# A change to a kernel

A Trainium2 kernel in raw Bass. Each change is traced through the code before it is run; then its result is given, and at the end why.

## The inputs

From the reference program:

~~~python
D_MODEL = 2048
BATCH = 1
SEQ = 256
DEPTH = 2
CTX_LEN = 256
GRID_W = 64
N_EVEN = (DEPTH + 1) // 2
N_ODD = DEPTH // 2
ADA_CHUNKS = 6
NORM_EPS = 1e-6
A_WIDTH = D_MODEL // 2
A_HEAD_DIM = 64
A_HEADS = A_WIDTH // (2 * A_HEAD_DIM)
ROPE_BASE = 10000.0
Q_BLOCK = 128
B_WIDTH = D_MODEL - A_WIDTH
B_HEAD_DIM = 64
B_HEADS = B_WIDTH // B_HEAD_DIM
DECAY_LORA = 64
ICLR_LORA = 64
GATE_LORA = 160
GN_EPS = 64e-5
B_COLS = 3 * B_WIDTH + 2 * DECAY_LORA + 2 * ICLR_LORA + GATE_LORA
IN_COLS = 3 * A_WIDTH + B_COLS
CONV_WIDTH = 31
CONV_CH = D_MODEL
D_FF = 4 * D_MODEL
kernel_name = 'hybrid_diffattn_rwkv7_conformer_dit'
~~~

The reference program's inputs, by name, type and shape:

~~~text
x: float32 [1, 256, 2048]
c: float32 [1, 2048]
ctx: float32 [1, 256, 2048]
c_ctx: float32 [2048]
ada_w: float32 [2, 2048, 12288]
ada_b: float32 [2, 12288]
norm1_g: float32 [2, 2048]
norm2_g: float32 [2, 2048]
mlp_w1: float32 [2, 2048, 8192]
mlp_w2: float32 [2, 8192, 2048]
mix_in_w: float32 [1, 2048, 6560]
mix_out_w: float32 [1, 2048, 2048]
q_norm_g: float32 [1, 64]
k_norm_g: float32 [1, 64]
lambda_q1: float32 [1, 64]
lambda_k1: float32 [1, 64]
lambda_q2: float32 [1, 64]
lambda_k2: float32 [1, 64]
subln_g: float32 [1, 128]
shift_mu: float32 [1, 3488]
decay_w0: float32 [1, 2, 1024]
decay_up: float32 [1, 2, 64, 1024]
iclr_a0: float32 [1, 2, 1024]
iclr_up: float32 [1, 2, 64, 1024]
gate_up: float32 [1, 160, 1024]
k_k: float32 [1, 1024]
k_a: float32 [1, 1024]
r_k: float32 [1, 16, 64]
gn_w: float32 [1, 1024]
gn_b: float32 [1, 1024]
conv_pw1_w: float32 [1, 2048, 4096]
conv_pw1_b: float32 [1, 4096]
conv_dw_w: float32 [1, 31, 2048]
conv_dw_b: float32 [1, 2048]
conv_ln_g: float32 [1, 2048]
conv_ln_b: float32 [1, 2048]
conv_pw2_w: float32 [1, 2048, 2048]
conv_pw2_b: float32 [1, 2048]
~~~

## The kernel

This version passes the check below. Parts that the changes do not touch are left out, as marked.

~~~python
from contextlib import ExitStack
import itertools
import numpy as np
import concourse.bass as bass
from concourse import mybir
ALU = mybir.AluOpType
ACT = mybir.ActivationFunctionType
F32 = mybir.dt.float32
F32R = mybir.dt.float32r
AX_X = mybir.AxisListType.X
P = 128
D = 2048
KT = D // P
SEQ = 256
TOK = 512
# ... lines 16 to 20 left out
HEADS = 8
HD = 64
# ... lines 23 to 28 left out
TAPS = 31
# ... lines 30 to 73 left out
class Steps:
    def __init__(self, eng, sem):
        self.eng, self.sem, self.base, self.n = eng, sem, 0, 0
    def inc(self, ins):
        ins.then_inc(self.sem, 1)
        self.n += 1
    def wait(self):
        self.eng.wait_ge(self.sem, self.base + self.n)
    def link(self, ins):
        self.inc(ins)
        self.wait()
# ... lines 85 to 96 left out
(C_MR, C_MK, C_MV, C_A0, C_A1, C_KK, C_KA, C_RK, C_GW, C_GB) = range(10)
C_HR, C_OR, C_OKA = 10, 13, 16
# ... lines 99 to 109 left out
class Pass:
    def __init__(self, reg, off):
        self.reg, self.off = reg, off
    def n(self, per, c=0):
        return self.reg * per + (self.off * per + c)
    def ds(self, n, first=0):
        return bass.ds(self.reg * n + (self.off * n + first), n)
    def next(self):
        return Pass(self.reg, self.off + 1)
    def last(self):
        return Pass(self.reg, self.off - 1)
# ... lines 121 to 128 left out
        sb("blk", P, P)
        sb("table", P, HEADS, C_N)
        sb("cur", P, C_N)
# ... lines 132 to 144 left out
        sb("t12", P, 2, TOK)
        sb("a", P, 2, TOK)
        sb("kd", P, 2, TOK)
        sb("lw", P, 2, 4, P)
# ... lines 149 to 190 left out
def build_trunk(nc, a, out):
    with ExitStack() as top:
        def sb(stack, name, shape, dt=F32):
            return stack.enter_context(nc.sbuf_tensor(name, shape, dt))
        def sem(name):
            return top.enter_context(nc.semaphore(name))
# ... lines 197 to 199 left out
        ps = top.enter_context(nc.psum_tensor("ps", [P, 8, NB], F32))
# ... lines 201 to 207 left out
        part = line[:, 2:4, :]
# ... lines 209 to 211 left out
        ident = sb(top, "ident_t", [P, P])
# ... lines 213 to 222 left out
        epsc = sb(top, "epsc", [P, 2])
# ... lines 224 to 253 left out
        rw, at = rwkv_memory(nc)
# ... lines 255 to 288 left out
        dve_s, act_s = sem("dve_steps"), sem("act_steps")
# ... lines 290 to 298 left out
        def send(sp, src, n, before, between=None):
# ... lines 300 to 349 left out
        def pe_product(pe, m, groups, before_chunk=None, bank_free=None):
            for c in range(NCH):
# ... lines 352 to 355 left out
                for g, (stationary, wc, x_hi, x_lo, dst, opens) in enumerate(groups):
                    if c == 0 and bank_free:
                        bank_free(g)
                    for kk in range(CHUNK):
                        k = c * CHUNK + kk
                        first, last = k == 0, k == KT - 1
# ... lines 362 to 387 left out
        def pe_transposes(pe, n0, src, tiles):
            per = NB // (tiles * P)
            for i in range(KT // per):
# ... lines 391 to 393 left out
                for j in range(per):
                    for t in range(tiles):
                        k = i * per + j
                        o = (j * tiles + t) * P
                        tr = pe.transpose(ps[:, n % 4, o:o + P], src[:, t, k * P:(k + 1) * P], ident[:, :])
                tr.then_inc(tr_ps, 1)
        def pe_first_turns(pe, k0, k1):
            for k in range(k0, k1):
                if k >= 4:
                    pe.wait_ge(xt_ok, k - 3)
                for t in range(4):
                    tr = pe.transpose(ps[:, k % 4, t * P:(t + 1) * P], xn4[:, t, k * P:(k + 1) * P], ident[:, :])
                tr.then_inc(tr_ps, 1)
# ... lines 407 to 410 left out
        def dve_first_columns(dve, steps, p):
            dve.wait_ge(col_ps, 2 * p + 2)
            for st in range(2):
                for o in (4 * p, 16 + 4 * p):
                    ins = nc.vector.tensor_tensor(mcol[:, 32 * st + o:32 * st + o + 4], ps[:, 6, COLS + 32 * st + o:COLS + 32 * st + o + 4],
# ... lines 416 to 419 left out
            steps.wait()
# ... lines 421 to 424 left out
            steps.wait()
# ... lines 426 to 466 left out
        def act_deviation(act, steps, q):
            squares_at[q] = steps.base + steps.n
            act.wait_ge(norm_sum, q)
            nc.scalar.activation(small[:, 4:6], small[:, 0:2], ACT.Sqrt, scale=1.0 / D, bias=epsc[:, 0:1]).then_inc(norm_std, 1)
# ... lines 471 to 506 left out
        def act_stats(act, q, x, xn, tiles):
# ... lines 508 to 511 left out
            nc.scalar.activation(small[:, 4:4 + tiles], small[:, 0:tiles], ACT.Sqrt, scale=1.0 / D,
                                 bias=epsc[:, 0:1]).then_inc(norm_std, 1)
# ... lines 514 to 532 left out
        def gate_bias(pool, l, c):
            pool.dma_start(gate[:, :], a["ada_b"][l:l + 1, c * D:(c + 1) * D].to_broadcast([P, D])).then_inc(gate_in, 16)
        def gate_part(pool, n, l, c, g):
# ... lines 536 to 538 left out
            pool.dma_start(gate[:, :], mod_d[l, g:g + 1, c * D:(c + 1) * D].to_broadcast([P, D]), accum_op=ALU.add).then_inc(gate_in, 16)
# ... lines 540 to 596 left out
        def piece_step(dve, n):
            b, k = divmod(n, KT)
            acc, scale = macc[b % 3], s32[:, k, 0:1]
            dve.wait_ge(piece_in[n % M_BUF], 16 * (n // M_BUF + 1))
            if k == 0:
                if b >= 3:
                    dve.wait_ge(mrow_ps, b - 2)
                nc.vector.tensor_scalar(acc, piece[n % M_BUF], scale, None, ALU.mult).then_inc(macc_ok, 1)
# ... lines 605 to 650 left out
        def turn_root(act, n):
# ... lines 652 to 654 left out
            nc.scalar.activation(turn_std, turn_ss, ACT.Sqrt, scale=1.0 / HD, bias=epsc[:, 0:1]).then_inc(at_std, 1)
# ... lines 656 to 660 left out
        def turn_rows(dve, steps, n):
# ... lines 662 to 681 left out
            steps.wait()
            steps.link(nc.vector.tensor_tensor(groups, groups, over(cos), ALU.mult))
            nc.vector.tensor_tensor(rows, rows, turn[:, :, :], ALU.add).then_inc(at_rp, 1)
        def turn_tables(dve, steps):
            dve.wait_ge(at_cst, 16 * 9)
            halves = lambda t, h: t.rearrange("p t (x h d) -> p t x h d", h=2, d=HD // 4)[:, :, :, h, :]
            for cos, sin, gain in ((cos_q, sin_q, gain_q), (cos_k, sin_k, gain_k)):
# ... lines 689 to 693 left out
                steps.wait()
        def lambda_sums(dve, steps):
# ... lines 696 to 699 left out
            steps.wait()
# ... lines 701 to 710 left out
        rws = {n: sem("rw_" + n) for n in (
            "cst", "cst2", "lora", "init", "in", "gin", "k", "sq", "nrm_ps", "nrm", "a_ps", "a", "z_ps", "lw",
            "cum_ps", "cum", "v", "prod", "tr_ps", "tr", "sc_ps", "sc", "mb", "mt_d", "mbt_ps", "mt_a", "z_lev", "zz", "off_ps", "off_a", "off_d", "th", "th1",
            "rh_ps", "rh", "u_ps", "u", "o_ps", "o", "st_ps", "sp", "epi_ps", "om", "sqo", "pr",
            "g_ps", "y", "bv", "khd")}
        ZB, MB, GB, NTB = [0, 3], [7, 4], [6, 2], [4, 7]
        NT_DVE = 2 * (LEVELS - 1)
        NS = 2 * LEVELS
        SCB = [7, 2, 6, 0, 1, 3, 4, 7, 2, 6, 1, 3, 4, 7, 2, 6]
        late_half = lambda d: slice((1 - d) * HB, (2 - d) * HB)
        own_half = lambda d: slice(d * HB, (d + 1) * HB)
        def pair_scores(b):
            return rw["scl"] if b else rw["scc"]
        TRB = [3, 6, 0, 1, 3]
# ... lines 725 to 730 stand in the diff
        LAT = [False, False, True, True]
        def bc(x, n):
            return x.rearrange("p d (o t) -> p d o t", o=1).to_broadcast([P, x.shape[1], n, x.shape[2]])
# ... lines 734 to 740 left out
        def rwkv_pool(pool, first):
            R = rw["rkv"]
            def load_inputs(x):
# ... lines 744 to 749 left out
                pool.dma_start(R[:, 0, 1, 1:SEQ + 1], rwkv_d[x.ds(P), SEQ:TOK]).then_inc(rws["in"], 16)
# ... lines 751 to 769 left out
        def act_lora_loads(act):
            for j, r0 in enumerate((WL0, AL0)):
                act.dma_start(lora_in[:, j, :, 1:SEQ + 1], rwkv_d[r0:r0 + P, :].rearrange("p (s t) -> p s t", s=2)).then_inc(rws["lora"], 16)
            act.dma_start(gate_rows[:, 0, 1:SEQ + 1], rwkv_d[GL0:GL0 + P, SEQ:TOK]).then_inc(rws["lora"], 16)
            act.dma_start(gate_rows[0:32, 1, 1:SEQ + 1], rwkv_d[GL0 + P:GL0 + GATE, SEQ:TOK]).then_inc(rws["lora"], 16)
        def act_lora_squash(act):
            W = rws
            act.wait_ge(W["init"], 1)
            nc.scalar.activation(rw["th"][:, 0, :], rw["t12"][:, 0, :], ACT.Tanh).then_inc(W["cst2"], 1)
# ... lines 779 to 781 left out
            nc.scalar.activation(rw["sg"][:, 0, :], rw["t12"][:, 1, 0:SEQ], ACT.Sigmoid).then_inc(W["cst2"], 1)
            nc.scalar.activation(rw["sg"][0:32, 1, :], rw["t12"][0:32, 1, SEQ:TOK], ACT.Sigmoid).then_inc(W["cst2"], 1)
# ... lines 784 to 791 left out
                    src = src.rearrange("p (l d n) -> p l d n", l=LEVELS, d=2)
                act.dma_start(dst, src).then_inc(rws["cst"], 16)
        def rwkv_act(act, steps, attention):
# ... lines 795 to 801 stand in the diff
                    nc.scalar.activation(rw["a"][:, d, :], ps[:, prep_bank(x, d), :], ACT.Sigmoid,
                                         bias=rw["cur"][:, C_A0 + d:C_A0 + d + 1]).then_inc(W["a"], 1)
            def decays(x):
                for d in range(2):
# ... lines 806 to 813 stand in the diff
                    act.wait_ge(W["cum_ps"], x.n(4, n + 1))
                    src = ps[:, prep_bank(x, 5 + n), 0:2 * (P + 1)].rearrange("p (t s) -> p t s", t=2)
                    nc.scalar.activation(rw["ep"][:, d, 2 * pr:2 * pr + 2, :], src, ACT.Exp, scale=-C_DECAY)
                    nc.scalar.activation(rw["en"][:, d, 2 * pr:2 * pr + 2, :], src, ACT.Exp, scale=C_DECAY).then_inc(W["cum"], 1)
            def turned(x):
                for n, dst in enumerate([rw["vt"][:, :, :], rw["kht"][:, 0, :, :], rw["bht"][:, 0, :, :],
                                         rw["kht"][:, 1, :, :], rw["bht"][:, 1, :, :]]):
# ... lines 821 to 831 stand in the diff
                    h = own_half(e)
                    ins = nc.scalar.activation(rw["zz"][h, b, :, :].rearrange("p (i c) s -> p i c s", c=2),
                                               pair_scores(b)[h, :, :, h].rearrange("p c i s -> p i c s"), ACT.Copy)
                ins.then_inc(W["zz"], 1)
            def corners(x, h):
                act.wait_ge(W["off_ps"], x.n(8, h + 1))
                nc.scalar.activation(rw["nt"][:, h, :, :], ps[:, NTB[h], 0:4 * HB].rearrange("p (c s) -> p c s", c=4), ACT.Copy,
                                     scale=-1.0).then_inc(W["off_a"], 1)
# ... lines 840 to 853 left out
            def corner_out(x, b):
                act.wait_ge(W["off_ps"], x.n(8, 6 + 2 * b))
# ... lines 856 to 862 stand in the diff
                    level_values(x, k)
                    if k >= NT_DVE - 2:
# ... lines 865 to 869 left out
            def scan(x, last):
                for c in range(4):
# ... lines 872 to 884 left out
                    elif c == 2:
                        if not last:
                            exponentials(x.next(), (0, 1))
                    else:
                        if not last:
                            exponentials(x.next(), (2, 3))
# ... lines 891 to 899 stand in the diff
                scan(x, last)
            p0 = Pass(0, 0)
            def norm_and_exponentials():
                key_norm(p0)
                exponentials(p0, range(4))
            attention(lambda: rates(p0), lambda: decays(p0), norm_and_exponentials)
# ... lines 906 to 913 left out
        def dve_tables(dve, steps):
            W, V = rws, nc.vector
            R, T, cur = rw["rkv"], rw["table"], rw["cur"]
# ... lines 917 to 921 left out
            steps.wait()
# ... lines 923 to 930 left out
            steps.wait()
# ... lines 932 to 936 left out
            steps.wait()
        def dve_lora(dve, steps, part):
            W, V = rws, nc.vector
            R, T, cur = rw["rkv"], rw["table"], rw["cur"]
# ... lines 941 to 946 left out
            if part == 0:
                dve.wait_ge(W["lora"], 64)
                shift(two(rw["t12"][:, 0, :]), lora_in[:, 0, :, :], two(kd0), cur[:, 0:1], cur[:, 4:5]).then_inc(W["init"], 1)
                dve.wait_ge(W["init"], 1)
            elif part == 1:
                steps.inc(shift(two(rw["al"][:, :]), lora_in[:, 1, :, :], two(kd0), cur[:, 1:2], cur[:, 5:6]))
                steps.wait()
            elif part == 2:
                steps.inc(shift(rw["t12"][:, 1, 0:SEQ], gate_rows[:, 0, :], kd0[:, 0:SEQ], cur[:, 2:3], cur[:, 6:7]))
                steps.wait()
            else:
                shift(rw["t12"][0:32, 1, SEQ:TOK], gate_rows[0:32, 1, :], kd0[0:32, 0:SEQ], cur[0:32, 3:4], cur[0:32, 7:8]).then_inc(W["init"], 1)
# ... lines 959 to 963 left out
        def rwkv_dve(dve, steps, attention):
            W = rws
            V = nc.vector
            R, T, cur = rw["rkv"], rw["table"], rw["cur"]
            two = lambda x: x.rearrange("p (s t) -> p s t", s=2)
            kd0 = rw["kd"][:, 0, :]
            t12 = rw["t12"]
# ... lines 971 to 979 left out
            def shift_half(dst, n):
                steps.wait()
                steps.inc(V.tensor_scalar(dst, dst, cur[:, C_HR + n:C_HR + n + 1], None, ALU.mult))
            def shift_mix(dst, src, tmp, n):
                steps.wait()
# ... lines 985 to 1003 left out
            def shift_value(x, part):
                if part == 0:
                    steps.wait()
                    shift_sum(two(kd1), R[:, 2, :, :])
                elif part == 1:
# ... lines 1009 to 1031 stand in the diff
                dve.wait_ge(W["cum"], x.n(4, 2 * d + 2))
                en = rw["en"][:, d, :, IN[d]:IN[d] + P]
                steps.inc(V.tensor_tensor(rw["kh"][:, d, :, :], four(rw["kd"][:, d, :]), en, ALU.mult))
                steps.wait()
                V.tensor_tensor(rw["bh"][:, d, :, :], four(rw["a"][:, d, :]), en, ALU.mult).then_inc(W["khd"], 1)
            def scaled_queries(x):
                for d in range(2):
                    ep = rw["ep"][:, d, :, :]
                    steps.inc(V.tensor_tensor(rw["kx"][:, d, :, 0, :], four(rw["kk"][:, :]), ep[:, :, EX[d]:EX[d] + P], ALU.mult))
                    if d == 1:
                        steps.wait()
                    ins = V.tensor_tensor(rw["kx"][:, d, 2:4, 1, :], two(rw["r"][:, :]), ep[:, 2:4, IN[d]:IN[d] + P], ALU.mult)
                    if d == 0:
                        steps.inc(ins)
                ins.then_inc(W["prod"], 1)
            def chunk_decays(x):
                for c in range(3):
                    for d in range(2):
                        ins = V.tensor_tensor(rw["pm"][:, d, c, 0:1], rw["ep"][:, d, SCAN[d][c], EN[d]:EN[d] + 1],
                                              rw["en"][:, d, SCAN[d][c + 1], ST[d]:ST[d] + 1], ALU.mult)
                        steps.inc(ins)
            def mask_scores(x, c):
                for inst in range(4):
# ... lines 1055 to 1057 left out
                    if LAT[c]:
                        ins = V.tensor_tensor(rw["scl"][:, c - 2, inst, :].rearrange("p (q t) -> p q t", q=4),
                                              ps[:, SCB[n], :].rearrange("p (q t) -> p q t", q=4), m, ALU.mult)
                    else:
                        ins = V.tensor_tensor(rw["scc"][:, c, inst, :].rearrange("p (q t) -> p q t", q=2),
# ... lines 1063 to 1077 left out
            def own_blocks(x, b):
                dve.wait_ge(W["z_lev"], x.n(NS, NS - 1 + b))
                h = own_half(1)
                V.tensor_copy(rw["tt"][h, 2 * b:2 * b + 2, :, h].rearrange("p c i s -> p i c s"),
                              ps[h, ZB[b], :].rearrange("p (i c s) -> p i c s", c=2, s=HB)).then_inc(W["off_d"], 1)
            def turned_blocks(x, b):
                dve.wait_ge(W["off_ps"], x.n(8, 4 + 3 * b))
                V.tensor_copy(rw["zt"][:, b, :, :], ps[:, MB[b], 0:4 * HB].rearrange("p (j s) -> p j s", s=HB)).then_inc(W["off_d"], 1)
            def corner_out(x, b):
                dve.wait_ge(W["off_ps"], x.n(8, 6 + 2 * b))
# ... lines 1088 to 1103 stand in the diff
            def with_bonus(x):
                steps.wait()
                dve.wait_ge(W["bv"], x.n(1, 1))
                steps.inc(V.tensor_tensor(t12[:, 0, 0:SEQ], t12[:, 0, 0:SEQ], rw["bv"][:, :], ALU.add))
            def gated(x):
                steps.wait()
                dve.wait_ge(W["g_ps"], x.n(1, 2))
                V.tensor_tensor(yT[:, x.ds(1, HEADS), :], t12[:, 0:1, 0:SEQ], ps[:, EPI:EPI + 1, 0:SEQ], ALU.mult).then_inc(W["y"], 1)
            def bonus_sum(x):
                steps.inc(V.tensor_copy(rw["gn"][:, :], cur[:, C_GW:C_GB + 1]))
                steps.inc(V.tensor_tensor(t12[:, 1, 0:SEQ], rw["kd"][:, 0, SEQ:TOK], rw["kd"][:, 1, SEQ:TOK], ALU.add))
            def bonus_product(x):
                steps.wait()
# ... lines 1117 to 1143 stand in the diff
                    elif k == 7:
                        bonus_product(x)
                    elif k == 8:
                        chunk_decays(x)
                    elif k == 9:
# ... lines 1149 to 1167 left out
            def scan(x, last):
                for c in range(4):
                    dve.wait_ge(W["u_ps"], x.n(4, c + 1))
                    V.tensor_tensor(rw["u"][:, :, :], ps[:, 6, 0:4 * HD].rearrange("p (t s) -> p t s", t=4), rw["rh"][:, :, :],
# ... lines 1172 to 1179 stand in the diff
                    if c:
                        steps.link(V.tensor_tensor(new, src, old, ALU.add))
                        src = new
# ... lines 1183 to 1187 left out
                        corner_out(x, 1)
                    if c == 0 and not last:
                        dve.wait_ge(W["bv"], x.n(1, 1))
# ... lines 1191 to 1200 stand in the diff
            def outputs(x):
                dve.wait_ge(W["o_ps"], x.n(2, 2))
                steps.link(V.tensor_tensor(rw["o"][:, P:SEQ], ps[:, 2, 0:P], rw["o"][:, P:SEQ], ALU.add))
                V.tensor_tensor(rw["o"][:, 0:P], ps[:, 2, P:SEQ], rw["o"][:, 0:P], ALU.add).then_inc(W["o"], 1)
            def body(x, first, last):
# ... lines 1206 to 1217 stand in the diff
                    current(p0)
# ... lines 1219 to 1228 stand in the diff
            scaled_keys(p0, 0)
            scaled_keys(p0, 1)
            scaled_queries(p0)
            body(p0, True, False)
            for i in range(1, HEADS - 1):
# ... lines 1234 to 1241 stand in the diff
            gated(p7)
        def rwkv_pe(pe, attention):
            W = rws
            R = rw
            half = lambda h: slice(h * HD, (h + 1) * HD)
            def rates(x, bank_free):
                pe.wait_ge(W["in"], x.n(96, 96))
                bank_free()
                for d in range(2):
                    pe.matmul(ps[:, prep_bank(x, d), :], R["aup"][half(d), :], R["al"][half(d), :], start=True, stop=True).then_inc(W["a_ps"], 1)
            def decays(x, d):
                pe.wait_ge(W["a"], x.n(2, d + 1))
                for t in range(4):
                    mm = pe.matmul(ps[:, prep_bank(x, 2 + d), t * P:(t + 1) * P], R["th"][0:HD + 1, d, t * P:(t + 1) * P], R["wup"][0:HD + 1, d, :],
                                   start=True, stop=True)
# ... lines 1257 to 1264 stand in the diff
                if n == 1:
                    pe.wait_ge(W["nrm"], x.n(1, 1))
                if n >= 2:
                    pe.wait_ge(W["cum"], x.n(4, n - 1))
# ... lines 1269 to 1272 left out
            def turn(x, n):
# ... lines 1274 to 1277 left out
                if n == 4:
                    pe.wait_ge(W["tr"], x.n(5, 1))
                d, src = (n - 1) // 2, R["kh"] if n % 2 else R["bh"]
                for t in range(4):
                    tile = R["v"][:, t * P:(t + 1) * P] if n == 0 else src[:, d, t, :]
                    tr = pe.transpose(ps[:, TRB[n], t * P:(t + 1) * P], tile, ident[:, :])
                tr.then_inc(W["tr_ps"], 1)
            def scores(x, c, first):
                if c == 0:
                    pe.wait_ge(W["prod"], x.n(1, 1))
                    pe.wait_ge(W["tr"], x.n(5, 3))
                if c == 1:
                    pe.wait_ge(W["tr"], x.n(5, 5))
# ... lines 1291 to 1299 left out
            def free_of_scores(x, b):
                pe.wait_ge(W["sc"], x.n(16, max(m for m in range(16) if SCB[m] == b) + 1))
# ... lines 1302 to 1342 left out
            def corner_half(x, b):
                pe.wait_ge(W["zz"], x.n(NS + 2, NS + 1 + b))
                pe.wait_ge(W["off_d"], x.n(6, 1 + b))
# ... lines 1346 to 1363 left out
            def corner(x, b):
                pe.wait_ge(W["off_a"], x.n(6, 3 + b))
                pe.wait_ge(W["off_d"], x.n(6, 3 + 2 * b))
# ... lines 1367 to 1374 left out
            def mean(x):
                pe.wait_ge(W["o"], x.n(2, 2))
# ... lines 1377 to 1383 stand in the diff
                pe.matmul(ps[:, EPI, 0:SEQ], R["gup"][:, 0, :], R["sg"][:, 0, :], start=True, stop=False)
                pe.matmul(ps[:, EPI, 0:SEQ], R["gup"][0:32, 1, :], R["sg"][0:32, 1, :], start=False, stop=True).then_inc(W["g_ps"], 1)
            def bonus(x):
                pe.wait_ge(W["pr"], x.n(1, 1))
                pe.wait_ge(W["y"], x.n(1, 1))
# ... lines 1389 to 1401 stand in the diff
                for k in range(1, NS):
                    if k >= NT_DVE:
                        turn_last(x, k - NT_DVE)
                    if k < NT_DVE:
                        update(x, k)
                    if k in (2, 3):
# ... lines 1408 to 1413 stand in the diff
                update(x, NS - 1)
                corner_half(x, 0)
# ... lines 1416 to 1423 left out
            def outputs_of(c):
# ... lines 1425 to 1432 left out
                mm.then_inc(W["o_ps"], 1)
            def scan(x, last):
# ... lines 1435 to 1437 left out
                for c in range(4):
# ... lines 1439 to 1448 left out
                    if c == 0 and not last:
                        rates(x.next(), bonus_read)
                    elif c == 1:
                        if not last:
                            decays(x.next(), 1)
# ... lines 1454 to 1459 stand in the diff
                    if c % 2 == 0:
                        pe.wait_ge(W["off_a"], x.n(6, 5 + c // 2))
                        pe.wait_ge(W["off_d"], x.n(6, 4 + c))
# ... lines 1463 to 1479 left out
                            pe.wait_ge(W["o"], x.n(2, 1))
                        outputs_of(c)
# ... lines 1482 to 1491 stand in the diff
                if not last:
                    for n in range(5):
                        turn(x.next(), n)
            def body(x, first, last):
                inverse(x, first)
                scan(x, last)
            p0, p7 = Pass(0, 0), Pass(0, HEADS - 1)
            def first_rates():
# ... lines 1500 to 1503 left out
                rates(p0, lambda: pe.wait_ge(at_e, 4 * HEADS))
            def first_decays():
                decays(p0, 0)
                decays(p0, 1)
            def first_norm():
                key_norm(p0)
                decay_sums(p0, 0)
# ... lines 1511 to 1516 stand in the diff
            body(p0, True, False)
            for i in range(1, HEADS - 1):
                body(Pass(0, i), False, False)
            body(p7, False, True)
# ... lines 1521 to 1526 stand in the diff
        M_MLP1 = M_PW2 + 4
        B_OFF = Q_ALL
# ... lines 1529 to 1563 left out
        def late_step(dve, n):
            b, k = divmod(n, KT)
            acc, scale = lacc[:, b % 2, :], cvec[:, 3, k:k + 1]
            dve.wait_ge(late_in[n % L_BUF], 16 * (n // L_BUF + 1))
            if k == 0:
                if b >= 2:
                    dve.wait_ge(mrow_ps, ADA_M + b - 1)
                nc.vector.tensor_scalar(acc, lpiece[n % L_BUF], scale, None, ALU.mult).then_inc(macc_ok, 1)
# ... lines 1572 to 1645 left out
        def act_rest(act, steps):
# ... lines 1647 to 1683 left out
            for n in range(8):
# ... lines 1685 to 1689 left out
                for j in range(4):
                    src = ps[:, 4 + 2 * (n % 2) + j // 2, (j % 2) * SEQ:(j % 2 + 1) * SEQ]
                    bias = col_of("pw1b", (n % 2) * KT + 4 * b + j)
# ... lines 1693 to 1708 left out
            nc.scalar.activation(tmpa[:, 0, 0:SEQ], ps[:, 7, 0:SEQ], ACT.Sqrt, scale=1.0 / D, bias=epsc[:, 0:1]).then_inc(cstd_ok, 1)
# ... lines 1710 to 1723 left out
        def dve_rest(dve, steps):
            V = nc.vector
            stage_end(dve, 3)
            def modulation_columns():
# ... lines 1728 to 1730 left out
                steps.wait()
# ... lines 1732 to 1734 left out
                steps.wait()
# ... lines 1736 to 1809 left out
            def tap(f, t):
# ... lines 1811 to 1813 left out
                else:
                    dve.wait_ge(steps.sem, done[f])
                    ins = V.scalar_tensor_tensor(out=cu[:, f, :], in0=x, scalar=wt, in1=cu[:, f, :], op0=ALU.mult, op1=ALU.add)
                steps.inc(ins)
                done[f] = steps.base + steps.n
            def convolved():
                steps.wait()
# ... lines 1821 to 2066 left out
        def _(act):
# ... lines 2068 to 2114 left out
            A = at
# ... lines 2116 to 2124 left out
            def exponentials(i, ns):
                for n in ns:
# ... lines 2127 to 2129 left out
                    nc.scalar.activation(A["e"][:, n, :], ps[:, SC_BANKS[n], :], ACT.Exp, scale=HD ** -0.5,
                                         bias=A["st"][:, 28 + n:29 + n], accum_out=A["st"][:, 32 + n:33 + n]).then_inc(at_e, 1)
# ... lines 2132 to 2147 left out
            def attention(first_rates, first_decays, first_exponentials):
                keys(0)
                for n in range(HEADS + 1):
                    if n < HEADS:
                        exponentials(n, (0, 1, 2))
                    if n:
                        first_turned(n - 1)
                    if n == HEADS:
                        first_decays()
                    if n < HEADS:
                        exponentials(n, (3,))
                    if n:
                        squares(n - 1)
                    if n + 1 < HEADS:
                        keys(n + 1)
                    if n:
                        root(n - 1)
                    if n == 5:
                        act_lora_squash(act)
                    elif n == 3:
                        act_constant_loads(act)
                    if n == HEADS:
                        first_exponentials()
                    if n < HEADS:
                        act_ada(act, 0, (n + Q_AT) * NB, n + Q_AT, 0, n * 16, 0)
                    if n == HEADS - 1:
                        first_rates()
# ... lines 2175 to 2177 left out
        def _(dve):
# ... lines 2179 to 2238 left out
            A = at
# ... lines 2240 to 2282 left out
            def attention(first_rows, first_keys, first_unit_keys):
                queries(0)
                for n in range(HEADS + 1):
                    if n < HEADS:
                        maxima(n)
                    if n >= 2:
                        rows_out(n - 2)
                    if n:
                        second_turned(n - 1)
                    if n == HEADS:
                        first_keys()
                    if n < HEADS:
                        first_map(n)
                        second_map(n)
                    if n + 1 < HEADS:
                        queries(n + 1)
                    if n:
                        outputs(n - 1)
                    if 1 <= n <= 4:
                        dve_lora(dve, steps, n - 1)
                    elif 5 <= n <= 7:
                        first_rows(n)
                    if n == 6:
                        dve_lora_ones(dve)
                rows_out(HEADS - 1)
                first_unit_keys()
# ... lines 2309 to 2311 left out
        def _(pe):
# ... lines 2313 to 2315 left out
            for q in range(ADA_A):
                for c in range(NCH):
                    pe_ada_chunk(pe, q, q, c, q % 2, q - 1 if q >= 2 else None)
                if q == 1:
# ... lines 2320 to 2325 left out
                    for k in range(KT):
                        tr = pe.transpose(ps[:, 7, k * TAPS:(k + 1) * TAPS], dwr[:, k * P:(k + 1) * P], ident[0:TAPS, 0:TAPS])
# ... lines 2328 to 2359 left out
            A = at
            def turned(i):
# ... lines 2362 to 2371 left out
                for t in range(4):
                    tr = pe.transpose(ps[:, 0, t * P:(t + 1) * P], k[:, t, :], ident[:, :])
                tr.then_inc(at_tp, 1)
                for t in range(2):
                    tr = pe.transpose(ps[:, 1, t * P:(t + 1) * P], q[:, t, :], ident[:, :])
# ... lines 2377 to 2387 left out
            def maps_turned(i):
                for t in range(2):
                    pe.wait_ge(at_p, i * 2 + (t + 1))
                    for k in range(4):
                        tr = pe.transpose(ps[:, k // 2, (k % 2) * SEQ + t * P:(k % 2) * SEQ + (t + 1) * P],
# ... lines 2393 to 2405 left out
            def outputs_turned(i):
                pe.wait_ge(at_on, i + 1)
                for t in range(2):
                    tr = pe.transpose(ps[:, 5, SEQ + t * P:SEQ + (t + 1) * P], A["on"][:, t, :], ident[:, :])
                tr.then_inc(at_ot, 1)
            def attention(first_rates, first_decays, first_norm):
                turned(0)
                for n in range(HEADS + 1):
                    if n < HEADS:
                        scores(n)
                    if n >= 2:
                        outputs_turned(n - 2)
                    if n < HEADS:
                        weights(n, 0)
                        weights(n, 1)
                    if n:
                        maps_turned(n - 1)
                    if n < HEADS:
                        weights(n, 2)
                    if n == HEADS:
                        first_decays()
                    if n:
                        values(n - 1)
                    if n + 1 < HEADS:
                        turned(n + 1)
                    if n < HEADS:
                        weights(n, 3)
                    if n == HEADS - 1:
                        first_rates()
                first_norm()
                outputs_turned(HEADS - 1)
# ... lines 2437 to 2455 left out
~~~

## The check

Each version is built for the chip and then run in the instruction-level simulator with its race detector on. The run must end, and the outputs must be finite and agree with the reference within bounds. A version can fail by a data race, a semaphore race, a deadlock, NaN or inf, wrong values, a read of memory that it has not written, or a refusal by the build. The simulator fills memory that was never written with NaN and refuses most reads of bytes that still belong to an earlier tile.

## Change 1, to the kernel above

~~~diff
--- before.py
+++ after.py
@@ -725,6 +725,10 @@
         EPI = 5
         PREP = [5, 7, 5, 7, 5, 7, 5, 7, 5]
         FIRST_PREP = [2, 7, 2, 7, 2, 7, 2, 7, 2]
+        def norm_bank(x):
+            return 2 if x.off == 0 else 4
+        def norm_back_bank(x):
+            return 7 if x.off == 0 else 4
         def prep_bank(x, n):
             return (FIRST_PREP if x.off == 0 else PREP)[n]
         RHB = [0, 1]
@@ -795,7 +799,7 @@
             W = rws
             four = lambda b: ps[:, b, :].rearrange("p (t s) -> p t s", t=4)
             def rates(x):
-                act.wait_ge(W["k"], x.n(1, 1))
+                act.wait_ge(W["k"], x.n(2, 1))
                 nc.scalar.activation(rw["t12"][:, 0, :], rw["k"][:, :], ACT.Square, scale=rw["cur"][:, C_KK:C_KK + 1]).then_inc(W["sq"], 1)
                 for d in range(2):
                     act.wait_ge(W["a_ps"], x.n(2, d + 3))
@@ -806,8 +810,8 @@
                     act.wait_ge(W["z_ps"], x.n(2, d + 3))
                     nc.scalar.activation(rw["lw"][:, d, :, :], four(prep_bank(x, 2 + d)), ACT.Sigmoid).then_inc(W["lw"], 1)
             def key_norm(x):
-                act.wait_ge(W["nrm_ps"], x.n(1, 1))
-                nc.scalar.activation(rw["t12"][:, 1, :], ps[:, prep_bank(x, 4), :], ACT.Sqrt).then_inc(W["nrm"], 1)
+                act.wait_ge(W["nrm_ps"], x.n(2, 1))
+                nc.scalar.activation(rw["t12"][:, 1, 0:8], ps[:, norm_bank(x), 0:8], ACT.Sqrt).then_inc(W["nrm"], 1)
             def exponentials(x, ns):
                 for n in ns:
                     d, pr = n // 2, n % 2
@@ -821,11 +825,11 @@
                     act.wait_ge(W["tr_ps"], x.n(5, n + 1))
                     nc.scalar.activation(dst, four(TRB[n]), ACT.Copy, scale=-1.0 if n in (2, 4) else 1.0).then_inc(W["tr"], 1)
             def deviation_squares(x):
-                act.wait_ge(W["om"], x.n(1, 1))
+                act.wait_ge(W["om"], x.n(2, 1))
                 nc.scalar.activation(rw["t12"][:, 0, 0:SEQ], rw["o"][:, :], ACT.Square).then_inc(W["sqo"], 1)
             def deviation(x):
-                act.wait_ge(W["epi_ps"], x.n(3, 3))
-                nc.scalar.activation(rw["t12"][:, 0, SEQ:TOK], ps[:, EPI, SEQ:TOK], ACT.Sqrt, scale=1.0 / HD, bias=epsc[:, 1:2]).then_inc(W["sqo"], 1)
+                act.wait_ge(W["epi_ps"], x.n(4, 3))
+                nc.scalar.activation(rw["t12"][:, 0, SEQ:SEQ + 4], ps[:, EPI, SEQ:SEQ + 4], ACT.Sqrt, scale=1.0 / HD, bias=epsc[:, 1:2]).then_inc(W["sqo"], 1)
             def packed(x, b):
                 act.wait_ge(W["sc"], x.n(16, 8 * b + 8))
                 for e in range(2):
@@ -856,7 +860,6 @@
                 nc.scalar.activation(rw["tt"][own_half(1), 2 * b:2 * b + 2, 2:4, late_half(1)].rearrange("p c i s -> p i c s"),
                                      ps[own_half(1), GB[b], 0:4 * HB].rearrange("p (i c s) -> p i c s", c=2, s=HB), ACT.Copy).then_inc(W["off_a"], 1)
             def inverse(x):
-                packed(x, 1)
                 corners(x, 0)
                 corners(x, 1)
                 for k in range(NT_DVE):
@@ -891,9 +894,10 @@
                 if not last:
                     turned(x.next())
             def body(x, first, last):
+                packed(x, 0)
                 if not first:
                     deviation_squares(x.last())
-                packed(x, 0)
+                packed(x, 1)
                 if not first:
                     deviation(x.last())
                 inverse(x)
@@ -1009,23 +1013,27 @@
                     shift_half(two(kd1), 2)
                 else:
                     shift_mix(two(rw["v"][:, :]), R[:, 2, :, :], two(kd1), 2).then_inc(W["v"], 1)
-            def decayed_keys(x):
-                dve.wait_ge(W["k"], x.n(1, 1))
+            def decayed_keys(x, part):
+                dve.wait_ge(W["k"], x.n(2, 1))
                 dve.wait_ge(W["v"], x.n(1, 2))
                 dve.wait_ge(W["a"], x.n(2, 2))
-                steps.link(V.tensor_scalar(rw["kd"][:, :, :], rw["a"][:, :, :], cur[:, C_KA:C_KA + 1], cur[:, C_OKA:C_OKA + 1], ALU.mult, ALU.add))
+                if part == 0:
+                    steps.inc(V.tensor_scalar(rw["kd"][:, :, :], rw["a"][:, :, :], cur[:, C_KA:C_KA + 1], cur[:, C_OKA:C_OKA + 1], ALU.mult, ALU.add))
+                    return
+                steps.wait()
                 kb = rw["k"][:, :].rearrange("p (o t) -> p o t", o=1).to_broadcast([P, 2, TOK])
                 steps.inc(V.tensor_tensor(rw["kd"][:, :, :], rw["kd"][:, :, :], kb, ALU.mult))
-            def key_scale(x, h):
-                if h == 0:
-                    dve.wait_ge(W["nrm"], x.n(1, 1))
-                    steps.link(V.tensor_scalar(t12[:, 1, :], t12[:, 1, :], 1e-12, None, ALU.max))
-                o = slice(h * SEQ, (h + 1) * SEQ)
-                steps.inc(V.reciprocal(t12[:, 0, o], t12[:, 1, o]))
+            def key_scale(x):
+                dve.wait_ge(W["nrm"], x.n(1, 1))
+                steps.link(V.tensor_scalar(t12[:, 1, 0:8], t12[:, 1, 0:8], 1e-12, None, ALU.max))
+                steps.link(V.reciprocal(t12[:, 1, 8:16], t12[:, 1, 0:8]))
+                V.tensor_copy(t12[:, 0, :].rearrange("p (j s) -> p j s", s=HD),
+                              t12[:, 1, 8:16].rearrange("p (j o) -> p j o", o=1).to_broadcast([P, 8, HD])).then_inc(W["k"], 1)
             def unit_keys(x):
                 steps.wait()
+                dve.wait_ge(W["nrm_ps"], x.n(2, 2))
                 steps.link(V.scalar_tensor_tensor(out=rw["kk"][:, :], in0=rw["k"][:, :], scalar=cur[:, C_KK:C_KK + 1],
-                                                  in1=t12[:, 0, :], op0=ALU.mult, op1=ALU.mult))
+                                                  in1=ps[:, norm_back_bank(x), :], op0=ALU.mult, op1=ALU.mult))
                 kkb = rw["kk"][:, :].rearrange("p (o t) -> p o t", o=1).to_broadcast([P, 2, TOK])
                 steps.link(V.tensor_tensor(rw["a"][:, :, :], rw["a"][:, :, :], kkb, ALU.mult))
             def scaled_keys(x, d):
@@ -1088,16 +1096,19 @@
                 V.tensor_copy(rw["tt"][own_half(0), 2 * b:2 * b + 2, 0:2, late_half(0)].rearrange("p c i s -> p i c s"),
                               ps[own_half(0), GB[b], 0:4 * HB].rearrange("p (i c s) -> p i c s", c=2, s=HB)).then_inc(W["off_d"], 1)
             def centred(x):
-                dve.wait_ge(W["epi_ps"], x.n(3, 2))
+                dve.wait_ge(W["epi_ps"], x.n(4, 2))
                 dve.wait_ge(W["o"], x.n(2, 2))
                 V.scalar_tensor_tensor(out=rw["o"][:, :], in0=ps[:, EPI, 0:SEQ], scalar=-1.0 / HD, in1=rw["o"][:, :],
                                        op0=ALU.mult, op1=ALU.add).then_inc(W["om"], 1)
-            def group_scale(x, h):
+            def group_scale(x):
                 dve.wait_ge(W["sqo"], x.n(2, 2))
-                steps.inc(V.reciprocal(t12[:, 1, h * P:(h + 1) * P], t12[:, 0, SEQ + h * P:SEQ + (h + 1) * P]))
+                steps.link(V.reciprocal(t12[:, 0, SEQ + 4:SEQ + 8], t12[:, 0, SEQ:SEQ + 4]))
+                V.tensor_copy(t12[:, 1, 0:SEQ].rearrange("p (j s) -> p j s", s=HD),
+                              t12[:, 0, SEQ + 4:SEQ + 8].rearrange("p (j o) -> p j o", o=1).to_broadcast([P, 4, HD])).then_inc(W["om"], 1)
             def normalised(x):
                 steps.wait()
-                steps.inc(V.tensor_tensor(t12[:, 0, 0:SEQ], rw["o"][:, :], t12[:, 1, 0:SEQ], ALU.mult))
+                dve.wait_ge(W["epi_ps"], x.n(4, 4))
+                steps.inc(V.tensor_tensor(t12[:, 0, 0:SEQ], rw["o"][:, :], ps[:, EPI, SEQ:TOK], ALU.mult))
             def affine(x):
                 steps.wait()
                 steps.inc(V.tensor_scalar(t12[:, 0, 0:SEQ], t12[:, 0, 0:SEQ], rw["gn"][:, 0:1], rw["gn"][:, 1:2], ALU.mult, ALU.add))
@@ -1117,27 +1128,26 @@
                 V.scalar_tensor_tensor(out=t12[:, 1, 0:SEQ], in0=t12[:, 1, 0:SEQ], scalar=cur[:, C_RK:C_RK + 1],
                                        in1=rw["r"][:, :], op0=ALU.mult, op1=ALU.mult).then_inc(W["pr"], 1)
             def bonus_values(x):
-                dve.wait_ge(W["epi_ps"], x.n(3, 1))
+                dve.wait_ge(W["epi_ps"], x.n(4, 1))
                 V.tensor_tensor(rw["bv"][:, :], ps[:, EPI, SEQ:TOK], rw["v"][:, SEQ:TOK], ALU.mult).then_inc(W["bv"], 1)
             def inverse(x, first, last):
                 for c in range(3):
                     mask_scores(x, c)
-                    if c == 0 and not first:
+                    if c == 1 and not first:
                         centred(x.last())
                 mask_scores(x, 3)
                 for k in range(NS):
                     masked(x, k)
                     if not first:
                         if k == 1:
-                            group_scale(x.last(), 0)
-                            group_scale(x.last(), 1)
-                        elif k == 2:
+                            group_scale(x.last())
+                        elif k == 3:
                             normalised(x.last())
-                        elif k == 3:
+                        elif k == 4:
                             affine(x.last())
-                        elif k == 4:
+                        elif k == 5:
                             with_bonus(x.last())
-                        elif k == 5:
+                        elif k == 6:
                             gated(x.last())
                     if k == 6:
                         bonus_sum(x)
@@ -1172,8 +1182,6 @@
                                     ALU.add).then_inc(W["u"], 1)
                     if c == 3:
                         break
-                    if c == 2 and not last:
-                        key_scale(x.next(), 0)
                     dve.wait_ge(W["st_ps"], x.n(3, c + 1))
                     src = ps[:, 3, 0:2 * HD].rearrange("p (d s) -> p d s", d=2)
                     new, old = sp[:, c % 2, :, :], sp[:, 1 - c % 2, :, :]
@@ -1191,10 +1199,12 @@
                         for part in range(3):
                             shift_value(x.next(), part)
                     if c == 1 and not last:
-                        decayed_keys(x.next())
+                        key_scale(x.next())
+                        decayed_keys(x.next(), 0)
                     if c == 2:
                         if not last:
-                            key_scale(x.next(), 1)
+                            decayed_keys(x.next(), 1)
+                            unit_keys(x.next())
                         dve.wait_ge(W["o_ps"], x.n(2, 1))
                         V.tensor_copy(rw["o"][:, :], ps[:, 2, 0:SEQ]).then_inc(W["o"], 1)
                         dve.wait_ge(W["o"], x.n(2, 1))
@@ -1206,12 +1216,10 @@
                 inverse(x, first, last)
                 scan(x, last)
                 if not last:
-                    unit_keys(x.next())
                     scaled_keys(x.next(), 0)
                     scaled_keys(x.next(), 1)
+                    scaled_queries(x.next())
                 outputs(x)
-                if not last:
-                    scaled_queries(x.next())
             p0, p7 = Pass(0, 0), Pass(0, HEADS - 1)
             def first_rows(n):
                 if n == 5:
@@ -1219,10 +1227,12 @@
                 for part in range(3):
                     (shift_key, shift_query, shift_value)[n - 5](p0, part)
             def first_unit_keys():
-                key_scale(p0, 0)
-                key_scale(p0, 1)
-                unit_keys(p0)
-            attention(first_rows, lambda: decayed_keys(p0), first_unit_keys)
+                key_scale(p0)
+            def first_keys():
+                decayed_keys(p0, 0)
+                decayed_keys(p0, 1)
+            attention(first_rows, first_keys, first_unit_keys)
+            unit_keys(p0)
             stage_end(dve, 2)
             dve.wait_ge(W["cst"], 64)
             steps.link(V.memset(rw["tt"][:, :, :, :], 0.0))
@@ -1234,8 +1244,7 @@
                 body(Pass(0, i), False, False)
             body(p7, False, True)
             centred(p7)
-            group_scale(p7, 0)
-            group_scale(p7, 1)
+            group_scale(p7)
             normalised(p7)
             affine(p7)
             with_bonus(p7)
@@ -1257,8 +1266,20 @@
                 mm.then_inc(W["z_ps"], 1)
             def key_norm(x):
                 pe.wait_ge(W["sq"], x.n(1, 1))
-                pe.wait_ge(W["lw"], x.n(2, 1))
-                pe.matmul(ps[:, prep_bank(x, 4), :], R["blk"][:, :], R["t12"][:, 0, :], start=True, stop=True).then_inc(W["nrm_ps"], 1)
+                if x.off == 0:
+                    pe.wait_ge(W["lw"], x.n(2, 1))
+                else:
+                    pe.wait_ge(W["off_d"], x.last().n(6, 5))
+                for t in range(4):
+                    mm = pe.matmul(ps[:, norm_bank(x), 2 * t:2 * t + 2], R["t12"][:, 0, t * P:(t + 1) * P], R["blk"][:, 0:P:HD], start=True, stop=True)
+                mm.then_inc(W["nrm_ps"], 1)
+            def key_back(x):
+                if x.off == 0:
+                    pe.wait_ge(W["cum"], x.n(4, 3))
+                pe.wait_ge(W["k"], x.n(2, 2))
+                for t in range(4):
+                    tr = pe.transpose(ps[:, norm_back_bank(x), t * P:(t + 1) * P], R["t12"][:, 0, t * P:(t + 1) * P], ident[:, :])
+                tr.then_inc(W["nrm_ps"], 1)
             def decay_sums(x, n):
                 d, pr = n // 2, n % 2
                 pe.wait_ge(W["lw"], x.n(2, 2))
@@ -1377,7 +1398,14 @@
                 pe.matmul(ps[:, EPI, 0:SEQ], R["blk"][:, :], R["o"][:, :], start=True, stop=True).then_inc(W["epi_ps"], 1)
             def variance(x):
                 pe.wait_ge(W["sqo"], x.n(2, 1))
-                pe.matmul(ps[:, EPI, SEQ:TOK], R["blk"][:, :], R["t12"][:, 0, 0:SEQ], start=True, stop=True).then_inc(W["epi_ps"], 1)
+                for t in range(2):
+                    mm = pe.matmul(ps[:, EPI, SEQ + 2 * t:SEQ + 2 * t + 2], R["t12"][:, 0, t * P:(t + 1) * P], R["blk"][:, 0:P:HD], start=True, stop=True)
+                mm.then_inc(W["epi_ps"], 1)
+            def scale_back(x):
+                pe.wait_ge(W["om"], x.n(2, 2))
+                for t in range(2):
+                    tr = pe.transpose(ps[:, EPI, SEQ + t * P:SEQ + (t + 1) * P], R["t12"][:, 1, t * P:(t + 1) * P], ident[:, :])
+                tr.then_inc(W["epi_ps"], 1)
             def gates(x):
                 pe.wait_ge(W["gin"], x.n(32, 32))
                 pe.wait_ge(W["sqo"], x.n(2, 2))
@@ -1389,13 +1417,13 @@
                 pe.matmul(ps[:, EPI, SEQ:TOK], R["blk"][:, :], R["t12"][:, 1, 0:SEQ], start=True, stop=True).then_inc(W["epi_ps"], 1)
             def inverse(x, first):
                 for c in range(4):
-                    if c == 0 and not first:
+                    if c == 2 and not first:
                         mean(x.last())
                     scores(x, c, first)
-                    if c == 2 and not first:
-                        variance(x.last())
                 opened(x, 0)
                 update(x, 0)
+                if not first:
+                    variance(x.last())
                 corners(x, 0)
                 corners(x, 1)
                 opened(x, 1)
@@ -1408,6 +1436,8 @@
                         opened_corner(x, k - 2)
                     if k == 1 and not first:
                         gates(x.last())
+                    elif k == 2 and not first:
+                        scale_back(x.last())
                     elif k == 8:
                         bonus(x)
                 update(x, NS - 2)
@@ -1454,6 +1484,7 @@
                     elif c == 2:
                         if not last:
                             decay_sums(x.next(), 0)
+                            key_back(x.next())
                     elif c == 3 and not last:
                         decay_sums(x.next(), 3)
                     pe.wait_ge(W["rh"], x.n(4, c + 1))
@@ -1482,10 +1513,8 @@
                     if c == 0:
                         corner(x, 1)
                         if not last:
+                            key_norm(x.next())
                             decays(x.next(), 0)
-                    elif c == 1:
-                        if not last:
-                            key_norm(x.next())
                     elif c == 2:
                         if not last:
                             decay_sums(x.next(), 2)
@@ -1511,6 +1540,7 @@
             attention(first_rates, first_decays, first_norm)
             for n in range(1, 4):
                 decay_sums(p0, n)
+            key_back(p0)
             stage_end(pe, 2)
             for n in range(5):
                 turn(p0, n)
@@ -1521,6 +1551,7 @@
             mean(p7)
             variance(p7)
             gates(p7)
+            scale_back(p7)
         M_OUT, M_MLP0 = MIX_M, MIX_M + 4
         M_PW1 = M_MLP0 + 32
         M_PW2 = M_PW1 + 8
~~~

### Trace

1. Hunks in order.
 - `norm_bank` is 2 for pass 0, else 4. `norm_back_bank` is 7 for pass 0, else 4.
 - ACT: `k`, `nrm_ps` and `om` become 2 per pass and `epi_ps` 4. The roots shrink to 8 and 4 columns. `packed(x, 1)` leaves `inverse` for `body`, ahead of `deviation`.
 - DVE: `decayed_keys` is split. `key_scale` and `group_scale` invert token-major values and broadcast them in `t12`. `unit_keys` and `normalised` read PSUM. `centred` moves to c=1, and the epilogue pieces move to k=1,3,4,5,6.
 - DVE scan: `key_scale` and part 0 at c=1; part 1 and `unit_keys` at c=2. `body` puts `scaled_queries(x.next())` before `outputs(x)`. The first pass and the tail follow suit.
 - PE: `key_norm` and `variance` become narrow products; `key_back` and `scale_back` are added. `mean`, `variance` and `key_norm` move.

2. Does the new layout compute the same numbers? `key_norm` has stationary `t12[:, 0, tP:(t+1)P]` [128 channels, 128 tokens] and moving `blk[:, 0:P:HD]` [128, 2], giving token-major columns 2t+h. The Trainium skill's TensorE page gives `lhsT.T @ rhs`. The copy sends column j=2t+h to columns 64j..64j+63, which is tile t, channels 64h..64h+63. Transposing tile t restores channel by token. The variance has the same form with j=0..3. Every product opens and closes alone, so shared-bank clears lose nothing. The maths agrees.

3. Are operands legal and written? ACT fills `t12[:, 1, 0:8]`, and the reciprocal fills 8:16 before the copy. ACT fills `SEQ:SEQ+4`, and the reciprocal fills the next four. `unit_keys` and `normalised` each take one PSUM tensor input. The transposes are fp32 into `ps` F32. All are fine.

4. Do counts match? `k`: shift_key gives 1, `key_scale` 2; for pass 3 the waits are 7 and 8. `nrm_ps`: `key_norm` then `key_back`. `epi_ps`: bonus 1, mean 2, variance 3, scale_back 4; the next bonus stands at k=8, after scale_back at k=2. `om`: centred 1, group_scale 2. Pass 7 ends with mean, variance, gates, scale_back, reaching 32. Each sequence has one incrementing queue, so no wait can be met by another's increment.

5. Is bank 4 free at `key_norm(x.next())`? `MB[1]` is 4. `corner(x, 1)` just before waits `off_a` 4 and `off_d` 5. The fifth `off_d` is `turned_blocks(x, 1)`, the DVE read of bank 4, and key_norm waits for it itself: `x.last().n(6, 5)`. Scan banks printed are 6, 3, 2, with RHB 0,1, TRB 3,6,0,1 and PREP 5,7. ACT reads columns 0:8, increments `nrm`, DVE increments `k`, then `key_back` overwrites. The next score in bank 4 follows `prod`, which follows `unit_keys`. No collision is left there.

6. Pass 0: norm bank 2 follows `lw` 1. Back bank 7 held `decay_sums(p0, 2)`, and `key_back` waits `cum` 3. `decay_sums(1)` in bank 2 waits `nrm`. `unit_keys(p0)` and `key_back(p0)` both precede their `stage_end`, and neither waits on the other's barrier. That closes.

7. Bank 5: is `mean(x.last())` ordered after `decay_sums(x, 3)` there is read? `scores(x, 0)` waits `prod`, which follows `cum` 4. Variance follows `om` 1 through `sqo` 1. Normalised waits `epi_ps` 4, and gates is already earlier on PE. Bonus waits `y`. Clean.

8. `t12` reuse: `deviation_squares` writes half 0 after `om` 1, which follows mean, issued on PE after `key_back`. `group_scale` writes half 1 after the bonus read of the earlier pass. `bonus_sum` rewrites half 1 at k=6, after normalised waited for scale_back at k=3. `key_scale` overwrites half 0 after `nrm`, hence after the product read it. Closed by those waits.

9. Could it deadlock in the inverse? PE: scores 0, 1, mean, scores 2, 3, opened, update 0, variance. DVE: masks 0, 1, centred, masks 2, 3, masked 0, masked 1, group_scale. ACT: packed 0 (`sc` 8), squares, packed 1 (`sc` 16), deviation. Nothing printed makes update 0 need ACT work after deviation. Scale_back comes after update 2, which needs masked 2; DVE waits for it only after masked 3. No cycle appears.

10. And in the scan? PE `key_norm` waits `sq`, issued on ACT before the `a` that `decays(x.next(), 0)` waits for next. DVE waits `nrm` at c=1. The line placing ACT's `key_norm` is left out, but `exponentials` stand at c=2. PE `key_back` at c=2 waits `k`, which DVE gives at c=1. DVE `unit_keys` at the end of c=2 needs only that. No cycle in the printed lines.

11. Does splitting `decayed_keys` expose `kd`, `a` or `k`? Part 0 reads `a` before `unit_keys` multiplies it, with `steps.wait()` between. `k` is rewritten only in the following pass. Harmless.

12. What protects `kx` when `scaled_queries(x.next())` precedes `outputs(x)`? It writes `rw["kx"][:, d, :, 0, :]` and `rw["kx"][:, d, 2:4, 1, :]`, with no pass index, so pass x+1 overwrites pass x. Formerly `outputs(x)` ran first, with `dve.wait_ge(W["o_ps"], x.n(2, 2))`, covering every PE output product.
 Waits now before that write, for x=0: `u_ps` 4 at c=3, `o_ps` 1 at c=2, and `cum` 8 in `scaled_keys(d=1)`. `cum` 8 comes from ACT after PE's `decay_sums(x.next(), 3)`, issued at the start of c=3, before `pe.wait_ge(W["rh"], x.n(4, c + 1))`. `khd` is only incremented by DVE.

13. Does PE read `kx` later than those? The body of `outputs_of` is left out. The printed write side fixes much: the scaled queries exist only in `kx[..., 1, :]`, for the two late chunks. The output lands channel by token in bank 2, read by `outputs` as `ps[:, 2, 0:P]`. The query-times-state term for c=3 must enter bank 2 after `pe.wait_ge(W["o"], x.n(2, 1))`, directly ahead of `outputs_of(c)`, whose last product raises `o_ps` to 2. Another term needs `u` of c=3, which DVE increments only after `u_ps` 4. So `outputs_of(3)` naturally runs while DVE has left the loop. DVE then issues `scaled_keys` and `scaled_queries` with nothing tied to `o_ps` 2. The Trainium skill's overview says unsynchronised engines on the same memory are a real hazard.

14. Could in-order PE completion rescue it? Only if the query product were issued before the product raising `u_ps` 4. The single call ending in the `o_ps` increment argues against this, though hidden lines could hold it. The same holds for passes 1 to 6; pass 7 has no next.

15. Weighing: layout, counts, banks 4, 5 and 7, and queue order hold. The one access that lost its ordering is the DVE write of `kx` against PE's last output products, first met at the end of pass 0. The forecast is a data race on SBUF `kx`, with the left-out body of `outputs_of` as the remaining doubt.

Verdict before the run: it fails with a data race (chance of passing: 27 in 100).

### Result

The version failed with a data race.

~~~text
RaceCondition: Single-core race (core 0)
WRITE(rw_kx) without proper synchronization with prior op READ(rw_kx) which is PE instruction #3452, but this WRITE is only synchronized with PE instructions through #3447.
Prior Instruction I-15600 :  PE Matmult out=[dt.float32@ps_set+1024:[[4096, 64], [1, 128]]] in=[dt.float32@rw_kx_set+896:[[2048, 64], [1, 128]], dt.float32@rw_sp_set:[[256, 64], [1, 64]]] start_tensor_calc=False stop_tensor_calc=False tile_size=(64, 64) tile_position=(0, 0) 
Current Instruction I-7452 : DVE TensorTensor out=[dt.float32@rw_kx_set+640:[[2048, 128], [256, 2], [1, 128]]] in=[dt.float32@rw_r_set:[[256, 128], [1, 256]], dt.float32@rw_ep_set+259:[[1032, 128], [129, 2], [1, 128]]] op=AluOpType.mult  update:S[dve_steps]++1
~~~

## Trying a fix

Steps 12 and 13 found it: DVE I-7452 writes `rw_kx` from +640, late chunks 2 and 3, while PE #3452 reads +896, chunk 3's queries; DVE is synchronised only through #3447. `outputs(x)` must precede `scaled_queries(x.next())`, supplying `o_ps` 2 and reading bank 2 before `prod`.

~~~diff
--- before.py
+++ after.py
@@ -1219,6 +1219,7 @@
                     scaled_keys(x.next(), 0)
                     scaled_keys(x.next(), 1)
+                outputs(x)
+                if not last:
                     scaled_queries(x.next())
-                outputs(x)
             p0, p7 = Pass(0, 0), Pass(0, HEADS - 1)
             def first_rows(n):
~~~

`outputs(x)` waits `o_ps` 2, raised by the last product of `outputs_of(3)`, before any `kx` write. Its reads of bank 2 again precede `prod`, which `scores` awaits before the first masks' banks 7, 2, 6, 0; `mean` no longer stands ahead to cover them. No count changes, and PE needs no new DVE event to reach `o_ps` 2. Left-out score and scan lines could still hide a second race. Chance of passing: 83 in 100.

The patched version passed the check.

The run confirms that the patched order passes; it does not test bank 2 alone, and the patched version was not run on a chip. The patch cures the fault and gives up only the early place of `scaled_queries`. "must precede" is too strong for `kx`: a wait on `o_ps` 2 just before `scaled_queries` would also order that write, with bank 2 then left to be ordered separately.

## Why change 1 failed

A write needs a wait that covers the earlier read of the same bytes on another engine. The rule comes from the message and from the Trainium skill's overview of independent engines. Before the change, the wait at the head of `outputs(x)` covered every output product, and the next pass's queries came after it. A chip would be exposed too: nothing orders that write after the last output products, so they could take the next pass's queries (not run).

The trace in hindsight. The forecast was right. Steps 12 and 13 decided it: the moved write, the lost `o_ps` 2, and the query-times-state product of c=3. Step 13 inferred the body of `outputs_of`; the message confirms that product and settles the doubt of step 14. Steps 9 and 10 leaned on left-out lines; the patched version ran to its end with their PE order unchanged, so no deadlock shows there.

Step 15 claims more than the printed lines support: "The one access that lost its ordering is the DVE write of `kx`". The read of `ps[:, 2, ...]` in `outputs(x)` likely lost its order too. `SCB[1]` is 2, `prod` came earlier, and `mean`, which waits `o` 2, moved from c=0 to c=2; only left-out lines, of `scores` or of `turn` before it, could hold a wait. The patched version puts `prod` after that read again, but no run tested bank 2 alone.

To carry over. When a producer for the next pass is moved ahead of a block that begins with a wait, list what that wait and block covered: both the single-buffered operand being overwritten and any buffer, such as a PSUM bank, whose reuse relied on the producer's semaphore coming after the block's reads.
